# A change to a kernel

A Trainium2 kernel in raw Bass. Each change is traced through the code before it is run; then its result is given, and at the end why.

## The inputs

From the reference program:

~~~python
D_MODEL = 1024
BATCH = 1
SEQ = 2048
DEPTH = 1
CHUNK = 64
SB_BLOCK = 128
PLE_DIM = 256
MIX_WIDTH = D_MODEL
SB_WIDTH = MIX_WIDTH // 2
ML_WIDTH = MIX_WIDTH - SB_WIDTH
SB_HEADS = 8
SB_HEAD_DIM = SB_WIDTH // SB_HEADS
ML_HEADS = 4
ML_HEAD_DIM = ML_WIDTH // ML_HEADS
CONV_K = 4
EPS = 1e-6
SPLIT_SIZES = (SB_WIDTH, SB_WIDTH, SB_WIDTH, SB_WIDTH, ML_WIDTH, ML_WIDTH, ML_WIDTH, ML_WIDTH, ML_WIDTH, ML_HEADS, ML_HEADS)
N_IN = 4 * SB_WIDTH + 5 * ML_WIDTH + 2 * ML_HEADS
kernel_name = 'hybrid_stickbreaking_mlstm_block'
_drawn_inputs = setup_inputs
def setup_inputs(seed: int = 0) -> dict:
    key = jax.random.key(seed)
    ks = jax.random.split(key, 15)
    nrm = jax.random.normal
    f32 = jnp.float32
    return {
        'x': nrm(ks[0], (BATCH, SEQ, D_MODEL), f32),
        'p': nrm(ks[1], (DEPTH, BATCH, SEQ, PLE_DIM), f32),
        'pre_norm_w': 1.0 + 0.05 * nrm(ks[2], (DEPTH, D_MODEL), f32),
        'w_in': nrm(ks[3], (DEPTH, D_MODEL, N_IN), f32) * D_MODEL ** -0.5,
        'ml_conv_w': nrm(ks[4], (DEPTH, CONV_K, 2 * ML_WIDTH), f32) * CONV_K ** -0.5,
        'ml_conv_b': 0.02 * nrm(ks[5], (DEPTH, 2 * ML_WIDTH), f32),
        'ml_i_bias': 0.1 * nrm(ks[6], (DEPTH, ML_HEADS), f32),
        'ml_f_bias': jnp.linspace(3.0, 6.0, ML_HEADS, dtype=f32)[None, :] + 0.01 * nrm(ks[7], (DEPTH, ML_HEADS), f32),
        'sb_norm_w': 1.0 + 0.05 * nrm(ks[8], (DEPTH, SB_WIDTH), f32),
        'ml_norm_w': 1.0 + 0.05 * nrm(ks[9], (DEPTH, ML_WIDTH), f32),
        'w_out': nrm(ks[10], (DEPTH, MIX_WIDTH, D_MODEL), f32) * MIX_WIDTH ** -0.5,
        'post_norm_w': 1.0 + 0.05 * nrm(ks[11], (DEPTH, D_MODEL), f32),
        'ple_w_up': nrm(ks[12], (DEPTH, PLE_DIM, D_MODEL), f32) * PLE_DIM ** -0.5,
        'ple_w_gate': nrm(ks[13], (DEPTH, D_MODEL, D_MODEL), f32) * D_MODEL ** -0.5,
        'ple_b_gate': 0.02 * nrm(ks[14], (DEPTH, D_MODEL), f32),
    }
def setup_inputs(seed=0):
    import zlib
    import numpy as np
    out = dict(_drawn_inputs(seed))
    spreads = {}
    factors = {'ml_conv_b': 5.754, 'ml_i_bias': 64.0, 'ple_b_gate': 22.889}
    for name, (base, spread) in spreads.items():
        noise = np.random.default_rng([zlib.crc32(name.encode()), seed]).standard_normal(out[name].shape)
        drawn = base * np.exp(spread * noise) if base else spread * noise
        out[name] = __import__('jax').numpy.asarray(drawn.astype(out[name].dtype))
    for name, factor in factors.items():
        out[name] = (out[name] * factor).astype(out[name].dtype)
    return out
~~~

## The kernel

This version passes the check below. Parts that the changes do not touch are left out, as marked.

~~~python
from contextlib import ExitStack
import concourse.bass as bass
import concourse.mybir as mybir
P = 128
F32 = mybir.dt.float32
F32R = mybir.dt.float32r
BF16 = mybir.dt.bfloat16
ALU = mybir.AluOpType
ACT = mybir.ActivationFunctionType
AX = mybir.AxisListType
SEQ, D_MODEL, PLE = 2048, 1024, 256
SB_WIDTH, ML_WIDTH = 512, 512
SB_HEADS, SB_DIM = 8, 64
ML_HEADS, ML_DIM = 4, 128
# ... lines 15 to 18 left out
TOK = SEQ // P
KT = D_MODEL // P
GROUP = 512
TG = SEQ // GROUP
BANKS = 4
GATES = 2 * ML_HEADS
GATE_COL = 4 * SB_WIDTH + 5 * ML_WIDTH
EARLY = (0, 1, 2, 4, 5)
LATE = (6, 3, 8, 7)
GROUPS = len(EARLY)
MASKED = -1e30
BIG = 2.0 ** 100
LN_MAX = 40.0
def until(engine, semaphore, count):
# ... lines 33 to 39 stand in the diff
        sems = []
        def sem(name):
            sems.append(ctx.enter_context(nc.semaphore(name)))
            return sems[-1]
# ... lines 44 to 52 left out
        mean_eps = sb("a_mean_eps", [P, 2])
        rstd = sb("a_rstd", [P, 2])
# ... lines 55 to 62 stand in the diff
        stage_lo = [sb(f"stage_lo{i}", [P, GROUP], F32R) for i in range(2)]
        conv_in = [t[:, 0:GROUP + HALO].bitcast(F32) for t in stage_hi]
        conv_out = [t[:].bitcast(F32) for t in stage_lo]
        pt = [ctx.enter_context(nc.psum_tensor(f"a_pt{i}", [P, GROUP], F32)) for i in range(2)]
        po = [ctx.enter_context(nc.psum_tensor(f"a_po{i}", [P, GROUP], F32)) for i in range(BANKS)]
# ... lines 68 to 80 left out
        wg_loaded = sem("wg_loaded")
        w_hi_done = sem("w_hi_done")
# ... lines 83 to 88 stand in the diff
        stored = [sem(f"stored{i}") for i in range(BANKS)]
        staged_hi = [sem(f"staged_hi{i}") for i in range(2)]
# ... lines 91 to 123 left out
        block = ctx.enter_context(nc.Block())
        @block.gpsimd
        def _(pool):
# ... lines 127 to 132 stand in the diff
            for n in range(4):
                ks = slice(n * KT // 4, (n + 1) * KT // 4)
                pool.dma_start(w_raw[:, ks, :], w_view[:, ks, 0:GROUP]).then_inc(first_w_loaded[n], 16)
            with nc.allow_non_contiguous_dma("eight gate columns"):
                pool.dma_start(wg_raw[:], w_view[:, :, GATE_COL:GATE_COL + GATES]).then_inc(wg_loaded, 16)
            with pool.Fori(0, TOK // 2) as n:
                for i in range(2):
# ... lines 140 to 142 left out
                    nc.gpsimd.tensor_tensor(m, mean_sq[:, i:i + 1], eps[:], ALU.add).then_inc(mean_eps_done, 1)
                    pool.wait_ge(mean_eps_done, 2 * n + (i + 1))
                    nc.gpsimd.tensor_tensor(rstd[:, i:i + 1], m, minus_half[:], ALU.pow).then_inc(rstd_done, 1)
            for g, columns in enumerate(EARLY[1:] + LATE[:1]):
                pool.wait_ge(w_lo_done, (g + 1) * KT)
                pool.dma_start(w_raw[:], w_view[:, :, columns * GROUP:(columns + 1) * GROUP]).then_inc(w_loaded, 16)
        @block.sync
        def _(sp):
# ... lines 151 to 154 left out
            def store_qk(n, t, rows, cols):
                i = t % 2
                sp.wait_ge(staged_hi[i], 2 * n + (t // 2 + 1))
                sp.dma_start(qk_hi[rows, cols], stage_hi[i][:, 0:GROUP].bitcast(F32)).then_inc(stored_hi[i], 16)
                sp.wait_ge(evacuated[t], n + 2)
                sp.dma_start(qk_lo[rows, cols], stage_lo[i][:].bitcast(F32)).then_inc(stored_lo[i], 16)
            def store_v(m, t):
                i, n = t % 2, m + 2 * TG
                rows = bass.ds((m * BANKS + t) * P, P)
# ... lines 164 to 196 left out
            for m in range(TG):
                for t in range(TG):
                    store_qk(m + TG, t, slice((m + TG) * P, (m + TG + 1) * P), slice(t * GROUP, (t + 1) * GROUP))
# ... lines 200 to 206 left out
            for m in range(2 * TG):
                for t in range(TG):
                    sp.wait_ge(staged[t], m + 2)
# ... lines 210 to 218 stand in the diff
            sp.wait_ge(u_stored, 16 * 2 * TOK)
        @block.scalar
        def _(act):
# ... lines 222 to 227 left out
            def high(q, j):
                for h in range(2):
                    act.wait_ge(xpose_done, 8 * q + (2 * j + h + 1))
                    nc.scalar.copy(uT_hi[:, 4 * h:4 * h + 4, bass.ds((4 * q + j) * P, P)],
                                   pt[h][:].rearrange("p (k t) -> p k t", k=4)).then_inc(u_hi_done, 1)
            def split(g, ks=range(KT)):
                if g > 0:
                    act.wait_ge(w_loaded, 16 * g)
                for k in ks:
# ... lines 237 to 242 left out
                    nc.scalar.copy(w_hi[:, k, :], w_raw[:, k, :]).then_inc(w_hi_done, 1)
# ... lines 244 to 250 left out
            def evacuate_conv(g):
                def silu(m, t):
                    act.wait_ge(tap_done, TG * CONV_K * m + CONV_K * (TG * TG * (g - 3) + t + 3))
                    act.wait_ge(stored[t], 16 * m + (16 * ((g - 3) * TG + 1)))
                    nc.scalar.activation(stage[t], conv_out[t % 2], ACT.Silu).then_inc(staged[t], 1)
                def tile(m, t):
                    act.wait_ge(out_ready, 4 * m + (16 * g + t + 2))
                    act.wait_ge(halo_done, TG * m + (TG * TG * (g - 3) + t + 1))
                    nc.scalar.copy(conv_in[t % 2][:, HALO:], po[t][:]).then_inc(evacuated[t], 1)
# ... lines 260 to 280 left out
            last_tiles(first_tile, lambda ks: split(1, ks))
            for g, evacuate in ((1, evacuate_hi(1, 1.0)),
# ... lines 283 to 294 stand in the diff
                              (tap_done, 2 * CONV_K)] +
                             [(s, 1) for s in evacuated + staged] +
                             [(s, 16) for s in stored + stored_hi + stored_lo]):
# ... lines 298 to 304 left out
            def low(q, j):
                for h in range(2):
                    dve.wait_ge(u_hi_done, 8 * q + (2 * j + h + 1))
                    hi = uT_hi[:, 4 * h:4 * h + 4, bass.ds((4 * q + j) * P, P)].bitcast(F32)
                    nc.vector.tensor_tensor(uT_lo[:, 4 * h:4 * h + 4, bass.ds((4 * q + j) * P, P)],
                                            pt[h][:].rearrange("p (k t) -> p k t", k=4), hi,
                                            ALU.subtract).then_inc(u_lo_done, 1)
            def split(g, ks=range(KT)):
                for k in ks:
                    dve.wait_ge(w_hi_done, KT * g + (k + 1))
                    nc.vector.tensor_tensor(w_lo[:, k, :], w_raw[:, k, :], w_hi[:, k, :].bitcast(F32),
                                            ALU.subtract).then_inc(w_lo_done, 1)
# ... lines 317 to 324 left out
            def convolve(g):
                def tile(m, t):
# ... lines 327 to 341 left out
                    for j in range(1, CONV_K):
                        dve.wait_ge(tap_done, TG * CONV_K * m + (CONV_K * (n + 2) + j))
                        nc.vector.scalar_tensor_tensor(out=out, in0=x_in_[:, j:j + GROUP], scalar=w[j], in1=out,
                                                       op0=ALU.mult, op1=ALU.add).then_inc(tap_done, 1)
# ... lines 346 to 362 left out
            last_tiles(first_tile, lambda ks: split(1, ks))
            for g, evacuate in ((1, evacuate_lo(1, 1.0)),
# ... lines 365 to 372 stand in the diff
                        dve.wait_ge(stored_hi[i], 16 * (6 * TG + 1))
                        dve.wait_ge(stored_lo[i], 16 * (6 * TG + 1))
                whole_group(dve.Fori, evacuate, lambda ks: split(g + 1, ks))
# ... lines 376 to 382 stand in the diff
            def turn(q, j):
                i = j % 2
                pe.wait_ge(x_read, 4 * q + (j + 3))
                for h in range(2):
                    pe.wait_ge(u_lo_done, 8 * q + (2 * j + h + 3))
                    for k in range(4):
                        mm = pe.transpose(pt[h][:, k * P:(k + 1) * P],
                                          xn[i][:, (4 * h + k) * P:(4 * h + k + 1) * P], ident[:])
                    mm.then_inc(xpose_done, 1)
            def first_tile(q, j):
                pe.wait_ge(evacuated[j], q + 1)
                pe.wait_ge(u_lo_done, 8 * q + (8 + 4))
                final = isinstance(q, int) and 4 * q + j == 4 * TG - 1
                for k in range(KT):
                    pe.wait_ge(w_lo_done, k + 1)
                    for n, (w_part, u_part) in enumerate(PARTS):
                        w, u = (w_hi, w_lo)[w_part], (uT_hi, uT_lo)[u_part]
                        mm = pe.matmul(po[j][:], w[:, k, j * P:(j + 1) * P], u[:, k, bass.ds(q * GROUP, GROUP)],
                                       start=(k == 0 and n == 0), stop=(k == KT - 1 and n == 2))
                    if final and k < KT - 1:
                        mm.then_inc(w_used, 1)
                mm.then_inc(out_ready, 1)
# ... lines 405 to 412 left out
            def group(g, transposed):
                for m in range(TG):
                    for t in range(BANKS):
                        pe.wait_ge(evacuated[t], TG * g + (m + 1))
                        first, final = (m, t) == (0, 0), (m, t) == (TG - 1, BANKS - 1)
                        for k in range(KT):
                            if first:
                                pe.wait_ge(w_lo_done, KT * g + (k + 1))
                            for n, (w_part, u_part) in enumerate(PARTS):
                                w, u = (w_hi, w_lo)[w_part], (uT_hi, uT_lo)[u_part]
# ... lines 423 to 427 left out
                                mm = pe.matmul(po[t][:], lhsT, rhs, start=(k == 0 and n == 0),
                                               stop=(k == KT - 1 and n == 2))
                            if final and k < KT - 1:
                                mm.then_inc(w_used, 1)
                        mm.then_inc(out_ready, 1)
            group(1, True)
            group(2, False)
# ... lines 435 to 452 stand in the diff
        def sem(name):
            return ctx.enter_context(nc.semaphore(name))
        def psum(name, shape):
            return ctx.enter_context(nc.psum_tensor(name, shape, F32))
        BUFS, YS, PARTS, QS, US = 12, 4, 3, 3, 3
# ... lines 458 to 523 left out
        consts_ready = sem("b_consts_ready")
        q_loaded = [sem(f"q_loaded{s}") for s in range(QS)]
        k_loaded = [sem(f"k_loaded{s}") for s in range(2)]
        v_loaded = [sem(f"b_v_loaded{s}") for s in range(2)]
# ... lines 528 to 560 left out
        def load_q(sp, n):
            head, group = groups[n]
            rows, cols, s = (slice(head * SB_DIM, (head + 1) * SB_DIM), slice(group * GROUP, (group + 1) * GROUP),
                             n % QS)
            for tile, part in ((qst_hi, qk_hi), (qst_lo, qk_lo)):
                sp.dma_start(tile[s][0:SB_DIM, :].bitcast(F32), part[rows, cols]).then_inc(q_loaded[s], 16)
                sp.dma_start(tile[s][SB_DIM:, :].bitcast(F32), part[rows, cols]).then_inc(q_loaded[s], 16)
        def load_k(sp, head, cols, loaded):
            rows = slice(SB_WIDTH + head * SB_DIM, SB_WIDTH + (head + 1) * SB_DIM)
            sp.dma_start(kst[head % 2][0:SB_DIM, cols].bitcast(F32), qk_hi[rows, cols]).then_inc(loaded, 16)
            sp.dma_start(kst[head % 2][SB_DIM:, cols].bitcast(F32), qk_lo[rows, cols]).then_inc(loaded, 16)
        def load_v(sp, head, tiles, loaded):
            rows = v_pair[head:head + 1, tiles.start * P:tiles.stop * P, :, :]
            sp.dma_start(v[head % 2][:, tiles, :].bitcast(F32), rows.rearrange("a (j p) b d -> p (a j) (b d)", p=P))\
                .then_inc(loaded, 16)
        def load_u(sp, f):
            sp.dma_start(u_in[f % US][:].bitcast(F32), u_pair[f % TOK]).then_inc(u_loaded[f % US], 16)
        H = ML_HEADS
        R = H * TOK
# ... lines 580 to 588 left out
        def _(pool):
# ... lines 590 to 595 left out
            nc.gpsimd.affine_select(out=ident_b[:], in_=ident_b[:], compare_op=ALU.not_equal, fill=1.0, base=0,
                                    pattern=[[-1, P]], channel_multiplier=1).then_inc(consts_ready, 1)
            nc.gpsimd.affine_select(out=future[:], in_=future[:], compare_op=ALU.is_gt, fill=MASK, base=0,
                                    pattern=[[-1, P]], channel_multiplier=1).then_inc(consts_ready, 1)
            nc.gpsimd.affine_select(out=ident[:], in_=ident[:], compare_op=ALU.not_equal, fill=1.0, base=0,
                                    pattern=[[-1, P]], channel_multiplier=1).then_inc(consts_ready, 1)
# ... lines 602 to 606 left out
            def split(m):
# ... lines 608 to 610 left out
                until(pool, av_done, m - PARTS + 1)
                nc.gpsimd.tensor_copy(hi[:, cols], raw).then_inc(hi_done, 1)
                pool.wait_ge(hi_done, m + 1)
                nc.gpsimd.tensor_tensor(lo[:, cols], raw, hi[:, cols].bitcast(F32), ALU.subtract).then_inc(lo_done, 1)
            def mlstm_constants():
                for t in (ml.ident, g.m_before, ml.ident_b, ml.hidden, ml.sel, ml.state):
                    nc.gpsimd.memset(t[:], 0.0).then_inc(g.zeroed, 1)
                nc.gpsimd.memset(g.one[:], 1.0).then_inc(g.consts_ready, 1)
                pool.wait_ge(g.zeroed, 6)
                for t in (ml.ident, ml.ident_b):
                    nc.gpsimd.affine_select(out=t[:], in_=t[:], compare_op=ALU.not_equal, fill=1.0, base=0,
# ... lines 622 to 629 stand in the diff
                    nc.gpsimd.memset(ml.vx[s][:, :, ML_DIM:ML_V], 1.0).then_inc(g.consts_ready, 1)
            for n in range(STEPS):
# ... lines 632 to 638 left out
        def _(sp):
# ... lines 640 to 648 left out
            def load_late_w(n):
                until(sp, late_w_lo_done, KT * (n - 1))
                cols = slice(LATE[n] * GROUP, (LATE[n] + 1) * GROUP)
                sp.dma_start(w_raw[:], w_view[:, :, cols]).then_inc(late_w_loaded, 16)
            def load_mlstm(c):
                sp.wait_ge(late_stored[0], 16 * ((len(LATE) - 1) * TOK // 2 + 1))
                sp.wait_ge(late_stored[1], 16 * ((len(LATE) - 1) * TOK // 2 + 1))
                rows = slice(c * P, (c + 1) * P)
# ... lines 657 to 661 left out
            def step(n):
# ... lines 663 to 691 left out
                if n == heads[SB_HEADS - 1] + V_LAG + 2:
                    sp.wait_ge(av_done, heads[SB_HEADS - 1])
                    for c in range(2):
                        sp.dma_start(ml.qk[c], ml_t[:, c * P:(c + 1) * P].rearrange("(j p) t -> p j t", p=P))\
                            .then_inc(ml.qk_loaded[c], 16)
                for k in range(4, KT):
                    if n == LATE_STEPS + (k - 4) // 2 + 1:
# ... lines 699 to 706 stand in the diff
                            .then_inc(g.f_loaded, 16)
                    sp.dma_start(g.i_row[:], rows[0]).then_inc(g.i_loaded, 16)
                    for h in range(H):
                        sp.dma_start(g.bias[h * TOK:(h + 1) * TOK, 0:1], ml_i_bias[0:1, h:h + 1].broadcast_to([TOK, 1]))\
# ... lines 711 to 731 stand in the diff
                sp.wait_ge(y_stored[s], 16 * len(groups) // 2)
                sp.wait_ge(late_stored[s], 16 * TILES // 2)
        @block.tensor
        def _(pe):
            def free_turned(slot):
                if slot >= 2:
                    kind, n = turnings[slot - 2]
                    if kind == "gates":
                        pe.wait_ge(g.dve, GATE_READ[n])
                    else:
                        pe.wait_ge(aT_done if kind == "job" else o_read, n + 1)
            def turn(m):
# ... lines 744 to 747 left out
                for r in range(r0, 4):
                    mm = pe.transpose(turned[slot % 2][:, r * P:(r + 1) * P], buf[(tile + r) % BUFS][:, key:key + P],
                                      ident[:])
                mm.then_inc(turned_done, 1)
# ... lines 752 to 784 left out
            def turn_o(m):
                if m in ends:
# ... lines 787 to 790 left out
                    for r in range(4):
                        mm = pe.transpose(turned[slot % 2][:, r * P:(r + 1) * P], o_sb[k % 2][:, r * P:(r + 1) * P],
                                          ident[:])
                    mm.then_inc(o_turned, 1)
            def project(n):
# ... lines 796 to 800 left out
                for i in passes:
                    k, part = i // 3, i % 3
# ... lines 803 to 849 left out
        def _(act):
# ... lines 851 to 880 left out
            def split_w(n):
                for late_n in range(1, len(LATE)):
                    for k in range(KT):
                        if n == split_step(late_n, k) + 1:
# ... lines 885 to 889 left out
                            nc.scalar.copy(w_hi[:, k, :], w_raw[:, k, :]).then_inc(late_w_hi_done, 1)
            def split_w_out(k):
                act.wait_ge(ml.norm_w_loaded, 32)
# ... lines 893 to 896 left out
            def gates_exp(n):
                if n == 21:
                    act.wait_ge(g.dve, 1)
                    nc.scalar.activation(g.sp_row[:], g.f_row[:], ACT.Exp).then_inc(g.act, 1)
# ... lines 901 to 909 left out
                if n == 41:
                    act.wait_ge(g.dve, 14)
                    nc.scalar.activation(g.carry_row[:], g.m_row[:], ACT.Exp, bias=g.m_col[:, 0:1], scale=-1.0)\
                        .then_inc(g.act, 1)
# ... lines 914 to 919 stand in the diff
                    carry_over(n - C_LAG)
                if has(n - R_LAG):
# ... lines 922 to 934 left out
        def _(dve):
            def scan(u):
# ... lines 937 to 944 left out
                nc.vector.tensor_tensor_scan(down, y[u % YS][:, 1:keys][:, ::-1], down, b[:, keys - 1:keys],
                                             ALU.add, ALU.subtract).then_inc(log_done, 1)
# ... lines 947 to 955 left out
            def seed(u):
                if not units[u][5]:
# ... lines 958 to 960 left out
                    nc.vector.tensor_tensor(last_key, carry[:, before:before + 1], last_key, ALU.subtract)\
                        .then_inc(seed_done, 1)
            def add_o(m):
                if m in ends:
                    k = ends.index(m)
                    dve.wait_ge(o_turned, k + 1)
                    until(dve, y_stored[k % 2], k // 2 * 16)
                    nc.vector.tensor_reduce(y_out[k % 2][:], turned[slot_of_out[k] % 2][:]
# ... lines 969 to 976 stand in the diff
                    dve.wait_ge(g.act, 2)
                    nc.vector.scalar_tensor_tensor(out=g.sp_row[:], in0=g.sp_row[:], scalar=LN_MAX, in1=g.f_row[:],
                                                   op0=ALU.min, op1=ALU.max).then_inc(g.dve, 1)
                if n == 25:
                    dve.wait_ge(g.dve, 2)
# ... lines 982 to 988 stand in the diff
                if n == 27:
                    dve.wait_ge(g.dve, 4)
# ... lines 991 to 996 left out
                if n == 34:
                    dve.wait_ge(g.dve, 6)
                    dve.wait_ge(g.zeroed, 2)
                    for h in range(H):
# ... lines 1001 to 1009 left out
                if n == 36:
                    dve.wait_ge(g.dve, 9)
                    nc.vector.tensor_tensor(g.chunk_decay[:], g.m_before[:], g.neg_m_end[:], ALU.add)\
                        .then_inc(g.dve, 2)
                if n == 39:
# ... lines 1015 to 1017 left out
                    nc.vector.tensor_scalar(ml.neg_m_row[:], g.a_max[:], g.m_col[:, 0:1], -1.0, ALU.max, ALU.mult)\
                        .then_inc(g.dve, 1)
                if n == 40:
# ... lines 1021 to 1026 stand in the diff
                    nc.vector.tensor_copy(ml.cols[:, 0:KEY, :, :].rearrange("p q h c -> p (q h c)"),
                                          bank[:, 0:KEY * R]).then_inc(g.dve, 1)
                    nc.vector.tensor_scalar_mul(ml.cols[:, KEY, :, :].rearrange("p h c -> p (h c)"),
                                                bank[:, KEY * R:(KEY + 1) * R], ML_SCALE).then_inc(g.dve, 1)
                    nc.vector.tensor_copy(ml.decay[:].rearrange("p h c -> p (h c)"), bank[:, 4 * R:5 * R])\
                        .then_inc(g.dve, 1)
            def split_w(n):
                for late_n in range(1, len(LATE)):
                    for k in range(KT):
                        if n == split_step(late_n, k) + 2:
                            dve.wait_ge(late_w_hi_done, KT * (late_n - 1) + k + 1)
                            nc.vector.tensor_tensor(w_lo[:, k, :], w_raw[:, k, :], w_hi[:, k, :].bitcast(F32),
                                                    ALU.subtract).then_inc(late_w_lo_done, 1)
            def split_w_out(k):
                dve.wait_ge(ml.norm_w_loaded, 32)
# ... lines 1042 to 1058 left out
def split_weights(nc, tiles, raw, hi, lo, loaded, hi_done, lo_done):
    N = len(raw)
    every = range(len(tiles))
    def load(sp, ks=every):
# ... lines 1063 to 1065 left out
    def high(act, ks=every):
        for k in ks:
            act.wait_ge(loaded[k % N], 16 * (k // N + 1))
            nc.scalar.copy(hi[k], raw[k % N][:, 0:D_MODEL]).then_inc(hi_done, 1)
    def low(dve, ks=every):
        for k in ks:
            dve.wait_ge(hi_done, k + 1)
            nc.vector.tensor_tensor(lo[k], raw[k % N][:, 0:D_MODEL], hi[k].bitcast(F32), ALU.subtract)\
                .then_inc(lo_done, 1)
# ... lines 1075 to 1080 stand in the diff
            return ctx.enter_context(nc.sbuf_tensor(name, shape, dt))
        H = ML_HEADS
        self.ident = sb("c_ident", [P, P])
        self.minus_half = sb("c_minus_half", [P, SB_HEADS + H])
# ... lines 1085 to 1093 stand in the diff
        self.decay = sb("c_decay", [P, H, TOK])
        self.state = sb("c_state", [P, H, ML_V + 3])
        self.vx = [sb(f"c_vx{s}", [P, H, ML_V + 3]) for s in range(2)]
# ... lines 1097 to 1099 left out
        self.norm_w_loaded = ctx.enter_context(nc.semaphore("c_norm_w_loaded"))
        self.qk_loaded, self.v_loaded, self.gates_loaded = (
            [ctx.enter_context(nc.semaphore(f"{name}{s}")) for s in range(2)]
            for name in ("c_qk_loaded", "c_v_loaded", "c_gates_loaded"))
class GateRows:
    def __init__(self, nc, ctx):
        def row(name, shape):
            return ctx.enter_context(nc.sbuf_tensor(name, shape, F32))
        def sem(name):
            return ctx.enter_context(nc.semaphore(name))
        H = ML_HEADS
        R = H * TOK
        self.bias = row("g_bias", [R, 2])
        self.i_row = row("g_i", [R, P])
        self.f_row = row("g_f", [R, P])
# ... lines 1115 to 1119 left out
        self.carry_row = row("g_carry", [R, P])
        self.floor_row = row("g_floor", [R, P])
        self.key_row = row("g_key", [R, P])
        self.m_col = row("g_m_col", [R, 2])
        self.ends = row("g_ends", [1, 2, H, TOK])
        self.m_before = row("g_m_before", [1, H, TOK])
        self.neg_m_end = row("g_neg_m_end", [1, H, TOK])
        self.chunk_decay = row("g_chunk_decay", [1, H, TOK])
        self.one = row("g_one", [1, P])
# ... lines 1129 to 1138 stand in the diff
        def sb(name, shape, dt=F32):
            return ctx.enter_context(nc.sbuf_tensor(name, shape, dt))
        def sem(name):
            return ctx.enter_context(nc.semaphore(name))
        def psum(name, shape):
            return ctx.enter_context(nc.psum_tensor(name, shape, F32))
        H, DV = ML_HEADS, ML_V
        ident, ident_b, hidden, sel, minus_half, eps = ml.ident, ml.ident_b, ml.hidden, ml.sel, ml.minus_half, ml.eps
        neg_m, cols, decay, state, vx = ml.neg_m, ml.cols, ml.decay, ml.state, ml.vx
        qk, gates = ml.qk, ml.gates
        qk_loaded, v_loaded, gates_loaded = ml.qk_loaded, ml.v_loaded, ml.gates_loaded
# ... lines 1150 to 1154 left out
        update = psum("c_update", [P, 2, 256])
# ... lines 1156 to 1553 left out
def layer_embedding(nc, p, ple_b_gate, residual, result, gate_hi, gate_lo, up_lo, ring, ring_loaded, tiles, h_stored):
    with ExitStack() as ctx:
        def sb(name, shape, dt=F32):
            return ctx.enter_context(nc.sbuf_tensor(name, shape, dt))
        def sem(name):
            return ctx.enter_context(nc.semaphore(name))
# ... lines 1560 to 1562 left out
        LOADS = 4
# ... lines 1564 to 1576 left out
        w_lo_done = sem("d_w_lo_done")
# ... lines 1578 to 1582 left out
        stored = [sem(f"d_stored{s}") for s in range(2)]
# ... lines 1584 to 1635 left out
        def _(pe):
# ... lines 1637 to 1647 left out
            def multiply(n, j, first):
                t, s = LOADS * n + j, j % 2
                until(pe, lo_done, 3 * t + 3)
                for b in range(4):
# ... lines 1652 to 1657 left out
                    for k in ks:
                        if first:
                            pe.wait_ge(w_lo_done, k + 1)
                        for i, (a, w) in enumerate(((hT_lo, w_hi), (hT_hi, w_lo), (hT_hi, w_hi))):
                            mm = pe.matmul(product[b][:], a[s][:, k, :], w[k][:, half],
# ... lines 1663 to 1690 left out
        def _(dve):
# ... lines 1692 to 1699 left out
            def step(n, j):
# ... lines 1701 to 1709 left out
                for b in range(2):
                    half = slice(b * GROUP, (b + 1) * GROUP)
# ... lines 1712 to 1716 left out
                nc.vector.tensor_tensor(gate[s][:], gate[s][:], h_in[j % LOADS][:], ALU.add).then_inc(sum_done, 1)
            low(0, 0)
            split_lo(dve)
            dve.wait_ge(bias_loaded, 16)
# ... lines 1721 to 1728 stand in the diff
    proj_n = scratch("proj_n", [SEQ, len(LATE) * GROUP])
# ... lines 1730 to 1737 stand in the diff
            return ctx.enter_context(nc.sbuf_tensor(name, shape, dt))
        w_raw = sb("w_raw", [P, KT, GROUP])
# ... lines 1740 to 1747 stand in the diff
        kst_or_w = spare[:, 4 * D_MODEL:6 * D_MODEL]
        v_or_qk = sb("v_or_qk", [P, TOK, 2 * SB_DIM], F32R)
        qk_slots = [v_or_qk[:, n * KT:(n + 1) * KT, :].rearrange("p j t -> p (j t)").bitcast(F32) for n in range(2)]
        ring_loaded = [ctx.enter_context(nc.semaphore(f"ring_loaded{n}")) for n in range(6)]
        ple_tiles = [w[k * P:(k + 1) * P, :] for w in (ple_w_gate[0], ple_w_up[0]) for k in range(w.shape[0] // P)]
        h_stored = [ctx.enter_context(nc.semaphore(f"h_stored{n}")) for n in range(2)]
        w_out_tiles = [w_out[0][k * P:(k + 1) * P, :] for k in range(KT)]
        ml = MlstmBuffers(nc, ctx, qk_slots)
        raw = w_raw[:].rearrange("p k n -> p (k n)")
# ... lines 1757 to 1763 stand in the diff
                    sp.dma_start(ml.norm_w[:, n * KT // 2:(n + 1) * KT // 2], w.rearrange("a (k p) -> p (a k)", p=P))\
                        .then_inc(ml.norm_w_loaded, 16)
# ... lines 1766 to 1772 stand in the diff
        layer_embedding(nc, p[0, 0], ple_b_gate, residual, out[0], w_out_hi, w_out_lo, up_lo, ring, ring_loaded,
                        ple_tiles, h_stored)
# ... lines 1775 to 1789 left out
~~~

## The check

Each version is built for the chip and then run in the instruction-level simulator with its race detector on. The run must end, and the outputs must be finite and agree with the reference within bounds. A version can fail by a data race, a semaphore race, a deadlock, NaN or inf, wrong values, a read of memory that it has not written, or a refusal by the build. The simulator fills memory that was never written with NaN and refuses most reads of bytes that still belong to an earlier tile. The race detector takes semaphore waits and drains, with what follows from them, as order. Queue order serves between TensorE's matmuls and transposes, except in the row-tile case below; on another engine it does not order a compute instruction's write after an earlier compute instruction's read, whatever the distance. It also counts as data races, when nothing orders them, two engines on one PSUM bank and 32-partition quadrant, reads included; two matmuls from different row tiles of one tiling mode into one bank and quadrant; and two Pool instructions in which different Q7 cores both read or both write the same 16 partitions, the cores being counted from each operand's start partition. A wait on an engine's compute instruction covers its earlier compute instructions. Most reads of SBUF or PSUM bytes last written under another tensor's name are refused, padding included.

## Change 1, to the kernel above

~~~diff
--- before.py
+++ after.py
@@ -33,7 +33,7 @@
     if not isinstance(count, int) or count > 0:
         engine.wait_ge(semaphore, count)
 def input_projection(nc, x, pre_norm_w, w_in, conv_w, conv_b, w_raw, w_hi, w_lo, qk_hi, qk_lo, v_pair, ml_t, u_pair,
-                     gates_t):
+                     gates_t, gates_stored):
     with ExitStack() as ctx:
         def sb(name, shape, dt=F32):
             return ctx.enter_context(nc.sbuf_tensor(name, shape, dt))
@@ -55,8 +55,8 @@
         uT_hi = sb("uT_hi", [P, KT, SEQ], F32R)
         uT_lo = sb("uT_lo", [P, KT, SEQ], F32R)
         wg_raw = sb("wg_raw", [P, KT, GATES])
-        wg_hi = sb("wg_hi", [P, KT, GATES], F32R)
-        wg_lo = sb("wg_lo", [P, KT, GATES], F32R)
+        wg_pair = sb("wg_pair", [P, KT, 2 * GATES], F32R)
+        wg_hi = sb("wg_hi", [P, KT, 2 * GATES], F32R)
         stage = [x_in[i // 2][:, i % 2 * GROUP:(i % 2 + 1) * GROUP] for i in range(BANKS)]
         HALO = CONV_K - 1
         stage_hi = [sb(f"stage_hi{i}", [P, GROUP + HALO + 1], F32R) for i in range(2)]
@@ -83,6 +83,7 @@
         w_lo_done = sem("w_lo_done")
         wg_hi_done = sem("wg_hi_done")
         wg_lo_done = sem("wg_lo_done")
+        wg_zeroed = sem("wg_zeroed")
         w_used = sem("w_used")
         out_ready = sem("out_ready")
         evacuated = [sem(f"evacuated{i}") for i in range(BANKS)]
@@ -127,6 +128,7 @@
             nc.gpsimd.memset(minus_half[:], -0.5).then_inc(half_ready, 1)
             nc.gpsimd.memset(eps[:], EPS).then_inc(half_ready, 1)
             nc.gpsimd.memset(ident[:], 0.0).then_inc(half_ready, 1)
+            nc.gpsimd.memset(wg_hi[:, :, GATES:].bitcast(F32), 0.0).then_inc(wg_zeroed, 1)
             pool.wait_ge(half_ready, 3)
             nc.gpsimd.affine_select(out=ident[:], in_=ident[:], compare_op=ALU.not_equal, fill=1.0, base=0,
                                     pattern=[[-1, P]], channel_multiplier=1).then_inc(ident_ready, 1)
@@ -210,9 +212,9 @@
                     sp.dma_start(ml_t[m * P:(m + 1) * P, t * GROUP:(t + 1) * GROUP], stage[t]).then_inc(stored[t], 16)
             for t in range(TG):
                 sp.wait_ge(evacuated[t], GROUPS * TG + 2)
-                sp.dma_start(gates_t[:, t * GROUP:(t + 1) * GROUP], stage[t][0:GATES, :]).then_inc(stored[t], 16)
+                sp.dma_start(gates_t[:, t * GROUP:(t + 1) * GROUP], stage[t][0:2 * GATES, :]).then_inc(gates_stored, 16)
             for t in range(BANKS):
-                sp.wait_ge(stored[t], 16 * ((GROUPS - 3) * TG + 2))
+                sp.wait_ge(stored[t], 16 * ((GROUPS - 3) * TG + 1))
             for i in range(2):
                 sp.wait_ge(stored_hi[i], 16 * (6 * TG + 1))
                 sp.wait_ge(stored_lo[i], 16 * (6 * TG + 1))
@@ -283,12 +285,13 @@
                                 (2, evacuate_hi(2, 1.0)), (3, evacuate_conv(3)), (4, evacuate_conv(4))):
                 if g == 2:
                     act.wait_ge(wg_loaded, 16)
-                    nc.scalar.copy(wg_hi[:], wg_raw[:]).then_inc(wg_hi_done, 1)
+                    nc.scalar.copy(wg_pair[:, :, 0:GATES], wg_raw[:]).then_inc(wg_hi_done, 1)
+                    nc.scalar.copy(wg_hi[:, :, 0:GATES], wg_raw[:]).then_inc(wg_hi_done, 1)
                 whole_group(act.Fori, evacuate, lambda ks: split(g + 1, ks))
             for t in (1, 3):
                 act.wait_ge(out_ready, 16 * GROUPS + (t + 2))
                 act.wait_ge(stored[t], 16 * ((GROUPS - 3) * TG + 1))
-                nc.scalar.copy(stage[t][0:GATES, :], po[t][0:GATES, :]).then_inc(evacuated[t], 1)
+                nc.scalar.copy(stage[t][0:2 * GATES, :], po[t][0:2 * GATES, :]).then_inc(evacuated[t], 1)
         @block.vector
         def _(dve):
             for s, count in ([(x_read, 1), (x_read, 1), (u_lo_done, 4), (w_used, KT - 1), (out_ready, 1),
@@ -365,8 +368,8 @@
                                 (2, evacuate_lo(2, 1.0)), (3, convolve(3)), (4, convolve(4))):
                 if g == 2:
                     dve.wait_ge(wg_hi_done, 1)
-                    nc.vector.tensor_tensor(wg_lo[:], wg_raw[:], wg_hi[:].bitcast(F32), ALU.subtract)\
-                        .then_inc(wg_lo_done, 1)
+                    nc.vector.tensor_tensor(wg_pair[:, :, GATES:], wg_raw[:], wg_pair[:, :, 0:GATES].bitcast(F32),
+                                            ALU.subtract).then_inc(wg_lo_done, 1)
                 if g == 3:
                     dve.wait_ge(conv_w_loaded, 16 * (CONV_K + 1))
                     for i in range(2):
@@ -376,7 +379,7 @@
             for t in (0, 2):
                 dve.wait_ge(out_ready, 16 * GROUPS + (t + 2))
                 dve.wait_ge(stored[t], 16 * ((GROUPS - 3) * TG + 1))
-                nc.vector.tensor_copy(stage[t][0:GATES, :], po[t][0:GATES, :]).then_inc(evacuated[t], 1)
+                nc.vector.tensor_copy(stage[t][0:2 * GATES, :], po[t][0:2 * GATES, :]).then_inc(evacuated[t], 1)
         @block.tensor
         def _(pe):
             PARTS = ((1, 0), (0, 1), (0, 0))
@@ -435,18 +438,19 @@
             with pe.Fori(3, GROUPS) as g:
                 group(g, True)
             pe.wait_ge(wg_lo_done, 1)
+            pe.wait_ge(wg_hi_done, 2)
+            pe.wait_ge(wg_zeroed, 1)
             for t in range(TG):
                 pe.wait_ge(evacuated[t], TG * GROUPS + 1)
                 for k in range(KT):
-                    for n, (w_part, u_part) in enumerate(PARTS):
-                        w, u = (wg_hi, wg_lo)[w_part], (uT_hi, uT_lo)[u_part]
-                        mm = pe.matmul(po[t][0:GATES, :], w[:, k, :], u[:, k, t * GROUP:(t + 1) * GROUP],
-                                       start=(k == 0 and n == 0), stop=(k == KT - 1 and n == 2))
+                    for n, (w, u) in enumerate(((wg_hi, uT_lo), (wg_pair, uT_hi))):
+                        mm = pe.matmul(po[t][0:2 * GATES, :], w[:, k, :], u[:, k, t * GROUP:(t + 1) * GROUP],
+                                       start=(k == 0 and n == 0), stop=(k == KT - 1 and n == 1))
                 mm.then_inc(out_ready, 1)
         return sems
 def attention_and_projection(nc, qk_hi, qk_lo, v_pair, u_pair, w_view, w_raw, w_hi, w_lo, spare, kst_or_w, v_or_qk, ml,
                              w_out_tiles, w_out_hi, w_out_lo, ml_t, y_rows, proj_n, ml_i_bias, ml_f_bias,
-                             gates_t, neg_m_rows, other_loads, ended):
+                             gates_t, gates_stored, neg_m_rows, other_loads, ended):
     with ExitStack() as ctx:
         def sb(name, shape, dt=F32):
             return ctx.enter_context(nc.sbuf_tensor(name, shape, dt))
@@ -622,8 +626,12 @@
                                             pattern=[[-1, P]], channel_multiplier=1).then_inc(g.consts_ready, 1)
                 nc.gpsimd.affine_select(out=ml.hidden[:], in_=ml.hidden[:], compare_op=ALU.is_ge, fill=MASKED, base=0,
                                         pattern=[[0, 2], [1, P]], channel_multiplier=-1).then_inc(g.consts_ready, 1)
-                nc.gpsimd.affine_select(out=ml.sel[:], in_=ml.sel[:], compare_op=ALU.not_equal, fill=1.0, base=0,
-                                        pattern=[[-1, H], [0, P]], channel_multiplier=1).then_inc(g.consts_ready, 1)
+                for part in range(M_PARTS):
+                    if part:
+                        pool.wait_ge(g.sel_ready, part)
+                    nc.gpsimd.affine_select(out=ml.sel[:], in_=ml.sel[:], compare_op=ALU.not_equal, fill=1.0,
+                                            base=-part * H, pattern=[[-1, H], [0, P]], channel_multiplier=1)\
+                        .then_inc(g.sel_ready, 1)
                 nc.gpsimd.memset(ml.minus_half[:], -0.5).then_inc(g.consts_ready, 1)
                 nc.gpsimd.memset(ml.eps[:], EPS).then_inc(g.consts_ready, 1)
                 for s in range(2):
@@ -699,8 +707,11 @@
                         sp.wait_ge(w_out_lo_done, k - 3)
                         load_w_out(k)
             def load_gates():
-                rows = gates_t.rearrange("(g h) (c t) -> g (h c) t", g=2, t=P)
+                sp.wait_ge(gates_stored, 16 * TG)
+                rows = gates_t.rearrange("(g h) (c t) -> g (h c) t", g=4, t=P)
                 sp.dma_start(g.f_row[:], rows[1]).then_inc(g.f_loaded, 16)
+                sp.dma_start(g.carry_row[:], rows[3]).then_inc(g.f_loaded, 16)
+                sp.dma_start(g.floor_row[:], rows[2]).then_inc(g.i_loaded, 16)
                 with nc.allow_non_contiguous_dma("eight biases"):
                     for h in range(H):
                         sp.dma_start(g.bias[h * TOK:(h + 1) * TOK, 1:2], ml_f_bias[0:1, h:h + 1].broadcast_to([TOK, 1]))\
@@ -711,21 +722,21 @@
                             .then_inc(g.i_loaded, 16)
             load_k(sp, 0, slice(0, GROUP), k_start_loaded)
             load_q(sp, 0)
-            load_u(sp, 0)
             load_v(sp, 0, slice(0, 4), v_start_loaded)
             load_q(sp, 1)
-            load_u(sp, 1)
             load_k(sp, 0, slice(GROUP, SEQ), k_loaded[0])
             load_v(sp, 0, slice(4, TOK), v_loaded[0])
-            load_q(sp, 2)
-            load_u(sp, 2)
-            load_k(sp, 1, slice(0, SEQ), k_loaded[1])
-            load_v(sp, 1, slice(0, TOK), v_loaded[1])
-            load_gates()
             for n in range(STEPS):
+                if n == 4:
+                    load_q(sp, 2)
+                    load_gates()
+                if n == 12:
+                    load_k(sp, 1, slice(0, SEQ), k_loaded[1])
+                if n == 16:
+                    load_v(sp, 1, slice(0, TOK), v_loaded[1])
                 if n == GATE_PE[2]:
-                    sp.wait_ge(g.dve, 13)
-                    sp.dma_start(neg_m_rows, ml.neg_m_row[:]).then_inc(ml.neg_m_stored, 16)
+                    sp.wait_ge(g.parts, 5)
+                    sp.dma_start(neg_m_rows.rearrange("a r t -> r a t"), ml.neg_m_parts[:]).then_inc(ml.neg_m_stored, 16)
                     other_loads(sp)
                 step(n)
             for s in range(2):
@@ -914,6 +925,8 @@
                 if n == 42:
                     act.wait_ge(g.dve, 15)
                     nc.scalar.activation(g.floor_row[:], g.floor_row[:], ACT.Exp).then_inc(g.act, 1)
+            for f in range(US):
+                load_u(act, f)
             act.preload_act_table_set("natural_log_exp_and_others")
             for n in range(STEPS):
                 if has(n - C_LAG):
@@ -969,8 +982,13 @@
                                             .rearrange("p (r b d) -> p r d b", r=4, b=2), AX.X, ALU.add)\
                         .then_inc(o_read, 1)
             def gates(n):
+                if n == 19:
+                    dve.wait_ge(g.f_loaded, 16 * (H + 2))
+                    nc.vector.tensor_tensor(g.f_row[:], g.f_row[:], g.carry_row[:], ALU.add).then_inc(g.sum, 1)
+                    dve.wait_ge(g.i_loaded, 16 * (H + 2))
+                    nc.vector.tensor_tensor(g.i_row[:], g.i_row[:], g.floor_row[:], ALU.add).then_inc(g.sum, 1)
                 if n == 20:
-                    dve.wait_ge(g.f_loaded, 16 * (H + 1))
+                    dve.wait_ge(g.sum, 1)
                     nc.vector.tensor_scalar(g.f_row[:], g.f_row[:], g.bias[:, 1:2], -1.0, ALU.add, ALU.mult)\
                         .then_inc(g.dve, 1)
                 if n == 24:
@@ -982,7 +1000,7 @@
                     nc.vector.tensor_tensor_scan(g.neg_b[:], g.sp_row[:], g.sp_row[:], 0.0, ALU.add, ALU.bypass)\
                         .then_inc(g.dve, 1)
                 if n == 26:
-                    dve.wait_ge(g.i_loaded, 16 * (H + 1))
+                    dve.wait_ge(g.sum, 2)
                     dve.wait_ge(g.dve, 3)
                     nc.vector.scalar_tensor_tensor(out=g.a_row[:], in0=g.i_row[:], scalar=g.bias[:, 0:1],
                                                    in1=g.neg_b[:], op0=ALU.add, op1=ALU.add).then_inc(g.dve, 1)
@@ -1021,6 +1039,17 @@
                     nc.vector.tensor_scalar(g.m_row[:], g.a_max[:], g.m_col[:, 0:1], None, ALU.max).then_inc(g.dve, 1)
                     dve.wait_ge(g.dve, 14)
                     nc.vector.tensor_tensor(g.floor_row[:], g.neg_b[:], g.m_row[:], ALU.subtract).then_inc(g.dve, 1)
+                if n in (41, 42, 43):
+                    part = n - 41
+                    if part:
+                        dve.wait_ge(g.parts, 2 * part)
+                    else:
+                        dve.wait_ge(g.dve, 13)
+                    nc.vector.tensor_copy(ml.neg_m_parts[:, part, :], ml.neg_m_row[:]).then_inc(g.parts, 1)
+                    if part < M_PARTS - 1:
+                        dve.wait_ge(g.parts, 2 * part + 1)
+                        nc.vector.tensor_tensor(ml.neg_m_row[:], ml.neg_m_row[:], ml.neg_m_parts[:, part, :],
+                                                ALU.subtract).then_inc(g.parts, 1)
                 if n == 47:
                     dve.wait_ge(g.pe, 3)
                     bank = turned[slot_of_gate[2] % 2]
@@ -1075,6 +1104,7 @@
     return load, high, low
 ML_V = ML_DIM + 1
 A, CARRY, FLOOR, KEY = range(4)
+M_PARTS = 3
 class MlstmBuffers:
     def __init__(self, nc, ctx, qk_slots):
         def sb(name, shape, dt=F32):
@@ -1085,9 +1115,10 @@
         self.eps = sb("c_eps", [P, SB_HEADS + H])
         self.ident_b = sb("c_ident_b", [P, P], BF16)
         self.hidden = sb("c_hidden", [P, 2, P], BF16)
-        self.sel = sb("c_sel", [H, H, P])
+        self.sel = sb("c_sel", [M_PARTS * H, H, P], BF16)
         self.neg_m_row = sb("c_neg_m_row", [H * TOK, P])
-        self.neg_m = sb("c_neg_m", [H, SEQ])
+        self.neg_m_parts = sb("c_neg_m_parts", [H * TOK, M_PARTS, P], BF16)
+        self.neg_m = sb("c_neg_m", [M_PARTS * H, SEQ], BF16)
         self.neg_m_stored = ctx.enter_context(nc.semaphore("neg_m_stored"))
         self.neg_m_loaded = ctx.enter_context(nc.semaphore("neg_m_loaded"))
         self.cols = sb("c_cols", [P, 4, H, TOK])
@@ -1129,10 +1160,13 @@
         self.i_loaded = sem("g_i_loaded")
         self.f_loaded = sem("g_f_loaded")
         self.dve = sem("g_dve")
+        self.sum = sem("g_sum")
         self.act = sem("g_act")
         self.pe = sem("g_pe")
         self.zeroed = sem("c_zeroed")
         self.consts_ready = sem("c_consts_ready")
+        self.sel_ready = sem("c_sel_ready")
+        self.parts = sem("g_parts")
 def mlstm_and_output_projection(nc, ml, x, w_hi, w_lo, post_norm_w, ml_t, proj_n, y_rows,
                                 residual, ring, ring_loaded, ring_tiles, h_stored):
     with ExitStack() as ctx:
@@ -1721,8 +1755,8 @@
             tile_steps(dve.Fori, step)
 def hybrid_block(nc, x, p, pre_norm_w, w_in, ml_conv_w, ml_conv_b, ml_i_bias, ml_f_bias, sb_norm_w, ml_norm_w,
                  w_out, post_norm_w, ple_w_up, ple_w_gate, ple_b_gate, out):
-    def scratch(name, shape):
-        return nc.dram_tensor(name, shape, F32, kind="Internal").ap()
+    def scratch(name, shape, dt=F32):
+        return nc.dram_tensor(name, shape, dt, kind="Internal").ap()
     qk_hi = scratch("qk_hi", [2 * SB_WIDTH, SEQ])
     qk_lo = scratch("qk_lo", [2 * SB_WIDTH, SEQ])
     ml_t = scratch("ml_t", [2 * ML_WIDTH, SEQ])
@@ -1730,8 +1764,8 @@
     v_pair = scratch("v_pair", [SB_HEADS, SEQ, 2, SB_DIM])
     u_pair = scratch("u_pair", [TOK, P, 2, KT, P])
     y_rows = scratch("y_rows", [SEQ, SB_WIDTH])
-    gates_t = scratch("gates_t", [GATES, SEQ])
-    neg_m_rows = scratch("neg_m_rows", [ML_HEADS * TOK, P])
+    gates_t = scratch("gates_t", [2 * GATES, SEQ])
+    neg_m_rows = scratch("neg_m_rows", [M_PARTS, ML_HEADS * TOK, P], BF16)
     residual = scratch("residual", [SEQ, D_MODEL])
     with ExitStack() as ctx:
         def sb(name, shape, dt=F32):
@@ -1740,8 +1774,9 @@
         w_split = sb("w_split", [P, 2, KT, GROUP], F32R)
         w_hi, w_lo = w_split[:, 0, :, :], w_split[:, 1, :, :]
         w_out_hi = w_split[:].rearrange("p a k n -> p (a k n)").rearrange("p (k n) -> p k n", k=KT)
+        gates_stored = ctx.enter_context(nc.semaphore("gates_stored"))
         ended = input_projection(nc, x[0], pre_norm_w, w_in[0], ml_conv_w[0], ml_conv_b, w_raw, w_hi, w_lo,
-                         qk_hi, qk_lo, v_pair, ml_t, u_pair, gates_t)
+                         qk_hi, qk_lo, v_pair, ml_t, u_pair, gates_t, gates_stored)
         spare = sb("spare", [P, KT * D_MODEL], F32R)
         w_out_lo = spare[:].rearrange("p (k n) -> p k n", k=KT)
         u_slots = [spare[:, k * D_MODEL:(k + 2) * D_MODEL] for k in (0, 2, 6)]
@@ -1757,7 +1792,7 @@
         ring = [raw[:, n * D_MODEL:(n + 1) * D_MODEL] for n in range(4)] + ml.gates
         def other_loads(sp):
             sp.wait_ge(ml.neg_m_stored, 16)
-            sp.dma_start(ml.neg_m[:], neg_m_rows.rearrange("(h c) t -> h (c t)", h=ML_HEADS))\
+            sp.dma_start(ml.neg_m[:], neg_m_rows.rearrange("a (h c) t -> (a h) (c t)", h=ML_HEADS))\
                 .then_inc(ml.neg_m_loaded, 16)
             with nc.allow_non_contiguous_dma("two norms' weights, a row tile in a column"):
                 for n, w in enumerate((sb_norm_w, ml_norm_w)):
@@ -1766,7 +1801,7 @@
         w_view = w_in[0].rearrange("(k p) n -> p k n", p=P)
         attention_and_projection(nc, qk_hi, qk_lo, v_pair, u_pair, w_view, w_raw, w_hi, w_lo, u_slots, kst_or_w,
                                  v_or_qk, ml, w_out_tiles, w_out_hi, w_out_lo, ml_t, y_rows, proj_n, ml_i_bias, ml_f_bias,
-                                 gates_t, neg_m_rows, other_loads, ended)
+                                 gates_t, gates_stored, neg_m_rows, other_loads, ended)
         mlstm_and_output_projection(nc, ml, x[0], w_out_hi, w_out_lo, post_norm_w, ml_t, proj_n, y_rows, residual,
                                     ring, ring_loaded, ple_tiles, h_stored)
         up_lo = v_or_qk[:].rearrange("p j t -> p (j t)").rearrange("p (k n) -> p k n", n=D_MODEL)
~~~

### Trace

1. Hunks in order.
- `input_projection` takes `gates_stored`.
- `wg_hi`/`wg_lo` [P,8,8] become `wg_pair` and `wg_hi` [P,8,16]. Semaphore `wg_zeroed` is new, and Pool zeroes `wg_hi[:, :, 8:]`.
- The SP tail stores 16 gate rows counted on `gates_stored`; its last wait on `stored[t]` drops by 16.
- ACT makes two copies of the gate weights, DVE writes the low half of `wg_pair`, and both evacuate 16 rows.
- PE runs two products per k instead of three, into `po[t][0:16]`.
- `ml.sel` becomes [12,4,128] BF16, built by three selects on `sel_ready`.
- `load_gates` waits on `gates_stored` and loads four row groups, two of them into `carry_row` and `floor_row`.
- SP's opening loads move: q2 and gates at n=4, k1 at 12, v1 at 16; `load_u` goes to ACT.
- DVE gains sums at n=19 and three BF16 parts at n=41..43; `neg_m`, `neg_m_parts` and two DRAM scratches change shape.

2. Gate arithmetic. Is the same sum formed? `wg_pair` is [hi | lo] against `uT_hi`; `wg_hi` is [hi | 0] against `uT_lo`. Rows 0..7 hold hi·u_hi + hi·u_lo, rows 8..15 hold lo·u_hi. That is the old three-term sum once the halves are added. `start` is at k=0, n=0 and `stop` at k=7, n=1, so each bank has one group. The output is 16 partitions × 512 fp32, exactly one bank wide.

3. Who writes the operands? Pool writes columns 8..15 of `wg_hi` (`wg_zeroed` 1). ACT writes `wg_pair[..0:8]` (`wg_hi_done` 1) and `wg_hi[..0:8]` (2). DVE waits for 1, which is the copy it reads, and writes `wg_pair[..8:]`. PE waits for `wg_lo_done` 1, `wg_hi_done` 2 and `wg_zeroed` 1. Every byte is written under its own name before the read. The Pool memset targets SBUF, which GpSimd may write.

4. Counts on `stored[t]`. Priming gives 16, and groups 3 and 4 give TG·2 = 8 stores, so the total is 16·9 = 144. The wait is 16·(2·4+1) = 144. The gate stores give `gates_stored` 4·16 = 64, and `load_gates` waits for `16 * TG` = 64. No wait is short, and DRAM `gates_t` is ordered before its read.

5. What did the removed +1 also protect? The source of the gate store is `stage[t][0:2 * GATES, :]`, and `stage` is a view of `x_in`, which lives in the ExitStack of `input_projection`. The old wait for `+2` made SP see those four reads finish before the block ended. The new tail waits only for conv stores, q/k stores and `u_stored`; none counts the gate stores. The last is issued after the final gate tile's evacuation, so it can be in flight when the function returns. The Trainium skill's DMA page states that completion is not FIFO per issuing engine and that the completion semaphore is the ordering available; the tail's later waits, on other semaphores, count only DMAs issued before it, so they do not cover it.

6. What takes those bytes next? The stack closes and `spare` [P, 8192] F32R, 32 KiB, is allocated next, after the same `w_raw` and `w_split`. `x_in` is allocated ahead of `a_mean_eps` and the 64 KiB `uT_hi`, in lines left out, so its exact offset cannot be read. It uses 2 × 4 KiB near the base of the freed region. `u_slots` are columns 0..2047, 2048..4095 and 6144..8191 of `spare`: KiB 0–16 and 24–32. `kst_or_w` has KiB 16–24.

7. When are they written? ACT now starts with `for f in range(US): load_u(act, f)`, and `load_u` has no wait. SP's k0, q0, v0 and q1 loads also precede `load_gates`, whose `gates_stored` wait stands only at n=4. So an early write to bytes that a gate store still reads has no semaphore edge. An engine barrier between blocks would order issue by the engines; it does not supply the store's completion count. Only an `x_in` wholly inside a region written later than n=4 would escape, and KiB 16–24 would have to be that region. With 8 KiB of `x_in` near the base, overlap with a u slot is the likely reading.

8. Gate rows on the other side. `gates_t` as g=4, h=4 gives rows[0]=i, [1]=f, [2]=i low, [3]=f low. `f_loaded` gets two rows and four biases, 96 = 16·(H+2); `i_loaded` likewise. At n=19 DVE adds `carry_row` into f and `floor_row` into i. n=20 waits for `g.sum` 1 and n=26 for 2, so in-place use is ordered. The later DVE write of `floor_row` follows the wait for 2. ACT's write of `carry_row` waits for `g.dve` 14, which covers the earlier DVE sum. This closes.

9. Parts. n=41: wait for dve 13, copy (1), wait 1, subtract (2). n=42: wait 2, copy (3), wait 3, subtract (4). n=43: wait 4, copy (5). SP waits for 5 before the store. Each in-place subtract follows the read it overwrites. Three BF16 parts carry about 24 bits, so precision holds. The load `(a h) (c t)` is regular, since a's stride 64·128 equals 4·2048.

10. `sel`. part·4+h selects partitions 0..11; each select waits for the one before. All six memsets are covered by `zeroed` 6. `consts_ready` loses one increment; its waits are in left-out lines, so a total-count wait cannot be checked.

11. Moved loads. q2 goes to slot 2, k1 and v1 to the second buffers, with semaphores unchanged. SP reaches n=4, 12 and 16 through `step(n)`, whose body is left out; the printed lines show no cycle.

12. Weighing. Arithmetic, loads and part counts close. The fault ranked first is the gate store's unfinished read of `stage` against the next phase's early writes, chiefly ACT's `load_u`. It follows from the dropped wait, with the exact address of `x_in` an unseen item. The count of `consts_ready` ranks second, as an unseen line. The forecast is a data race.

Verdict before the run: it fails with a data race (chance of passing: 36 in 100).

### Result

The version failed with a data race.

~~~text
RaceCondition: Single-core race (core 0)
WRITE(spare) without proper synchronization with prior op READ(x_in0) that updates gates_stored to 16, but this WRITE only waited on gates_stored >= 0. Both are SDMA packets (numbered per (queue, engine) ring, over the whole run, in the order their producers registered them): prior is packets on HWDGE queue of SP (qSPDynamicHW) engines 0,1,2,3,4,5,6,7,8,9,10,11,12,13,14,15 (#182 on engine 0); current is packets on HWDGE queue of Activation (qActDynamicHW) engines 0,1,2,3,4,5,6,7,8,9,10,11,12,13,14,15 (#0 on engine 0): different DMA queues, and nothing but a waited semaphore orders packets acro [cut]
Prior Instruction I-473 :  SP DMACopy wait:S[evacuated0]>=22 out=[dt.float32@gates_t_set:[[2048, 16], [1, 512]]] in=[dt.float32@x_in0_set:[[1024, 16], [1, 512]]] queue=qSPDynamicHW mode=Copy oob_is_err=True cce_op=AluOpType.bypass single_packet=False ant_dge_precooked=True  update:S[gates_stored]+=16
Current Instruction I-12598 : ACT DMACopy out=[dt.float32@spare_set:[[8192, 128], [1, 2048]]] in=[dt.float32@u_pair_set:[[2048, 128], [1, 2048]]] queue=qActDynamicHW mode=Copy oob_is_err=True cce_op=AluOpType.bypass single_packet=False ant_dge_precooked=True  update:S[b_u_loaded0]+=16
~~~

## Trying a fix

Steps 5 and 7 found it: I-473 is the t=0 gate store reading `x_in0`, and I-12598 is ACT's `load_u` writing `spare`, having waited for `gates_stored` 0. The message is cut. The SP tail must count all four stores, protecting every later writer, not ACT alone.

~~~diff
--- before.py
+++ after.py
@@ -214,4 +214,5 @@
                 sp.wait_ge(evacuated[t], GROUPS * TG + 2)
                 sp.dma_start(gates_t[:, t * GROUP:(t + 1) * GROUP], stage[t][0:2 * GATES, :]).then_inc(gates_stored, 16)
+            sp.wait_ge(gates_stored, 16 * TG)
             for t in range(BANKS):
                 sp.wait_ge(stored[t], 16 * ((GROUPS - 3) * TG + 1))
~~~

The tail issues four gate stores of 16 each, so `gates_stored` reaches 64 = `16 * TG` before SP leaves the block and the staging tiles are reused. No store depends on a later phase, so this wait adds no cycle, and the same wait in `load_gates` stays harmless. The remaining risk is a second fault that the first race hid, chiefly a left-out wait on `consts_ready` or a left-out use of `sel`. A pass is likely. Chance of passing: 83 in 100.

The patched version passed the check.

The run confirms the cure in the simulator; the patched version was not run on a chip. SP now counts all four reads before the tiles' memory is reused, as the kernel did before the change. That ACT's `load_u` comes after SP's wait rests on the join of the engines at the end of the block, whose code is not printed; the passing run bears it out. The overlap of the gate stores with the next phase's opening loads is given up, and the wait in `load_gates` becomes redundant. "must count all four stores" in the tail is too strong: a wait before each later writer of those bytes could also serve.

## Why change 1 failed

Only a waited completion semaphore orders two DMAs of which one is on SP's queue and the other on Activation's, as here: the message says so, and the Trainium skill's DMA page agrees. Before the change each gate store raised `stored[t]`, and SP waited for `16 * ((GROUPS - 3) * TG + 2)`, 160, before returning. That was the priming, eight conv stores and the gate store, so the tiles were free when `spare` took their bytes. On a chip the store could pick up `u` bytes as gate values, since nothing holds the write back; not run.

The trace in hindsight. The forecast before the first run was right. Steps 5 to 7 decided it. Step 1 lists `neg_m_parts` among what changes shape, but the diff adds it as a new tile. Step 5 leaves the v stores out of what the tail counts: `16 * (6 * TG + 1)` is the priming and 24 stores per slot, of which q and k give 16. Step 6 placed `x_in` by a guess over left-out lines, and the message settles that `spare` meets `x_in0`. Step 7's "KiB 16–24 would have to be that region" also rests on unseen lines, namely which `kst` slot lies in `kst_or_w`. The counts 144, 64 and 96 recompute. Step 10's doubt about `consts_ready` is settled for the simulator, because the patched version has the same constants code and passes. Step 11's absence of a cycle, which rests on the unseen body of `step(n)`, also stands in that run.

To carry over. When a DMA's increment moves to a new semaphore and its wait moves into a later phase, check which buffer the DMA reads and whether anything in the later phase, on any engine or queue, overwrites those bytes without being ordered after a wait for that DMA's completion.
